# A change to a kernel

A Trainium2 kernel in raw Bass. Each change is traced through the code before it is run; then its result is given, and at the end why.

## The inputs

From the reference program:

~~~python
D_MODEL = 2048
BATCH = 1
SEQ = 256
DEPTH = 1
CHUNK = 64
D_MIX = D_MODEL
HEAD_DIM = 128
LRU_HEADS = 6
D_LRU = LRU_HEADS * HEAD_DIM
CONV_A = 4
LRU_C = 8.0
CONV_GROUPS = 4
D_CONV = CONV_GROUPS * HEAD_DIM
CONV_B = 3
SB_HEADS = 6
D_SB = SB_HEADS * HEAD_DIM
Q_BLOCK = 128
IN_SPLIT_SIZES = (D_LRU, D_LRU, D_CONV, D_CONV, D_CONV, D_SB, D_SB, D_SB)
D_IN = 2 * D_LRU + 3 * D_CONV + 3 * D_SB
N_GROUPS = 4
EXPERTS_PER_GROUP = 8
N_EXPERTS = N_GROUPS * EXPERTS_PER_GROUP
TOP_K = 2
D_EXPERT = 512
ROW_BLOCK = 128
EPS = 1e-6
kernel_name = 'hymba_style_rglru_shortconv_stickbreak_hiermoe'
_drawn_inputs = setup_inputs
def setup_inputs(seed: int = 0) -> dict:
    key = jax.random.key(seed)
    ks = jax.random.split(key, 24)
    f32 = jnp.float32
    nrm = lambda k, shape, sc: jax.random.normal(k, shape, f32) * sc
    u = jax.random.uniform(ks[9], (DEPTH, D_LRU), f32, minval=0.9, maxval=0.999)
    sig = u ** (1.0 / LRU_C)
    lam = jnp.log(sig) - jnp.log1p(-sig)
    return {
        'x': jax.random.normal(ks[0], (BATCH, SEQ, D_MODEL), f32),
        'norm_mix': 1.0 + nrm(ks[1], (DEPTH, D_MODEL), 0.1),
        'w_in': nrm(ks[2], (DEPTH, D_MODEL, D_IN), D_MODEL ** -0.5),
        'conv_a_w': nrm(ks[3], (DEPTH, CONV_A, D_LRU), CONV_A ** -0.5),
        'conv_a_b': nrm(ks[4], (DEPTH, D_LRU), 0.02),
        'lru_wa': nrm(ks[5], (DEPTH, LRU_HEADS, HEAD_DIM, HEAD_DIM), HEAD_DIM ** -0.5),
        'lru_ba': nrm(ks[6], (DEPTH, D_LRU), 0.02),
        'lru_wx': nrm(ks[7], (DEPTH, LRU_HEADS, HEAD_DIM, HEAD_DIM), HEAD_DIM ** -0.5),
        'lru_bx': nrm(ks[8], (DEPTH, D_LRU), 0.02),
        'lru_lam': lam,
        'conv_b_w': nrm(ks[10], (DEPTH, CONV_B, D_CONV), CONV_B ** -0.5),
        'q_norm': 1.0 + nrm(ks[11], (DEPTH, HEAD_DIM), 0.1),
        'k_norm': 1.0 + nrm(ks[12], (DEPTH, HEAD_DIM), 0.1),
        'mix_norm': 1.0 + nrm(ks[13], (DEPTH, D_MIX), 0.1),
        'w_out': nrm(ks[14], (DEPTH, D_MIX, D_MODEL), D_MIX ** -0.5),
        'norm_ffn': 1.0 + nrm(ks[15], (DEPTH, D_MODEL), 0.1),
        'w_router_group': nrm(ks[16], (DEPTH, D_MODEL, N_GROUPS), D_MODEL ** -0.5),
        'b_router_group': nrm(ks[17], (DEPTH, N_GROUPS), 0.01),
        'w_router_expert': nrm(ks[18], (DEPTH, D_MODEL, N_EXPERTS), D_MODEL ** -0.5),
        'b_router_expert': nrm(ks[19], (DEPTH, N_EXPERTS), 0.01),
        'w_gate': nrm(ks[20], (DEPTH, N_EXPERTS, D_MODEL, D_EXPERT), D_MODEL ** -0.5),
        'w_up': nrm(ks[21], (DEPTH, N_EXPERTS, D_MODEL, D_EXPERT), D_MODEL ** -0.5),
        'w_down': nrm(ks[22], (DEPTH, N_EXPERTS, D_EXPERT, D_MODEL), D_EXPERT ** -0.5),
    }
def setup_inputs(seed=0):
    import zlib
    import numpy as np
    out = dict(_drawn_inputs(seed))
    spreads = {}
    factors = {'lru_ba': 8.0, 'lru_bx': 8.0, 'b_router_group': 8.0, 'b_router_expert': 4.225}
    for name, (base, spread) in spreads.items():
        noise = np.random.default_rng([zlib.crc32(name.encode()), seed]).standard_normal(out[name].shape)
        drawn = base * np.exp(spread * noise) if base else spread * noise
        out[name] = __import__('jax').numpy.asarray(drawn.astype(out[name].dtype))
    for name, factor in factors.items():
        out[name] = (out[name] * factor).astype(out[name].dtype)
    return out
~~~

## The kernel

This version passes the check below. Parts that the changes do not touch are left out, as marked.

~~~python
from contextlib import ExitStack
import numpy as np
import concourse.bass as bass
from concourse import mybir
F32 = mybir.dt.float32
F32R = mybir.dt.float32r
BF16 = mybir.dt.bfloat16
I32 = mybir.dt.int32
ALU = mybir.AluOpType
ACT = mybir.ActivationFunctionType
AX = mybir.AxisListType.X
P = 128
# ... lines 13 to 15 left out
def hymba_layer(nc, x, norm_mix, w_in, conv_a_w, conv_a_b, lru_wa, lru_ba, lru_wx, lru_bx, lru_lam,
                conv_b_w, q_norm, k_norm, mix_norm, w_out, norm_ffn, w_router_group, b_router_group,
                w_router_expert, b_router_expert, w_gate, w_up, w_down, out):
    _, SEQ, D = x.shape
    TILES = SEQ // P
    KC = D // P
# ... lines 22 to 26 left out
    NE = w_router_expert.shape[2]
    EG = NE // NG
    F = w_gate.shape[3]
    FC = F // P
    assert (TILES, KC, FC, HA, HB, HC) == (2, 16, 4, 6, 4, 6)
    PW = 256
    PIECE = KC * PW * 4
    MIX_RING, MOE_RING = 4, 8
# ... lines 35 to 43 left out
    N_OUT = D // PW
# ... lines 45 to 47 left out
    PARTS = 6
    SLOTS = 32
    QI = 4
    QUADS = NE // QI
    XQ = 4
# ... lines 53 to 58 stand in the diff
    w_out_p = w_out[0].rearrange("(c p) n -> p c n", p=P)
    w_gate_p = w_gate[0].rearrange("e (p c) f -> e p c f", c=KC)
    w_up_p = w_up[0].rearrange("e (p c) f -> e p c f", c=KC)
    w_down_p = w_down[0].rearrange("e (p c) n -> e p c n", c=FC)
    with ExitStack() as ctx:
        def sem(name):
            return ctx.enter_context(nc.semaphore(name))
        base = 16512
        def at(name, shape, dt, offset):
            return nc.alloc_sbuf_tensor_at(name, [P] + shape, dt, offset=base + offset)
        o_proj = 6 * PIECE + TILES * D * 4 + 2 * KC * SEQ * 4
# ... lines 70 to 72 left out
        ring = [at(f"ring{i}", [KC * PW], F32, ring_at[i]) for i in range(MOE_RING)]
        o = 6 * PIECE
        x_acc = at("x_acc", [TILES, D], F32, o)
        conv_a = at("conv_a", [HA, SEQ], F32, o)
        lru_u = at("lru_u", [HA, SEQ], F32, o + HA * SEQ * 4)
        o += TILES * D * 4
        hT = at("hT", [KC, 2, SEQ], F32R, o)
        hT_hi, hT_lo = hT[:, :, 0, :], hT[:, :, 1, :]
# ... lines 81 to 87 stand in the diff
        silu_sb = at("silu_sb", [FC, SLOTS], F32, o + 4096)
# ... lines 89 to 95 stand in the diff
        logitsT = at("logitsT", [SEQ], F32, o + 12288)
        chosen = at("chosen", [TILES, QI, SLOTS], F32, o + 13312)
        o += KC * SEQ * 4
        h_tok = at("h_tok", [TILES, D], F32, o)
        squares_x = at("squares_x", [TILES, D], F32, o + TILES * D * 4)
# ... lines 101 to 113 left out
        cross = at("cross", [NX + QI, NE], F32, o + 6 * SEQ * 4)
        match = at("match", [NX + QI, NE], F32, o + 6 * SEQ * 4 + (NX + QI) * NE * 4)
        o += 12 * SEQ * 4
        ident = at("ident", [P], F32, o)
        ones = at("ones", [P], F32, o + 512)
        w_rt = at("w_rt", [KC, NG + NE], F32, o + 1024)
        o += 1024 + KC * (NG + NE) * 4
        before = at("before", [P], BF16, o)
        ones_b = at("ones_b", [P], BF16, o + 256)
        fold = at("fold", [SLOTS], F32, o + 512)
        iota_s = at("iota_s", [SLOTS], F32, o + 640)
# ... lines 125 to 127 left out
        b_rt = at("b_rt", [NG + NE], F32, o + 1728)
        desc = at("desc", [12], F32, o + 1888)
        iota_e = at("iota_e", [NX + QI + NE], F32, o + 1952)
        tab = at("tab", [2 + NX], I32, o + 2176)
# ... lines 132 to 135 left out
        sel_b = at("sel_b", [TILES, NE], BF16, o + 2528)
# ... lines 137 to 157 left out
        ROUTER_PARS = 16 * 5
        banks = ctx.enter_context(nc.psum_tensor("banks", [P, 8, 512], F32))
        bank = [banks[:, i, :] for i in range(8)]
        AUX = 4
# ... lines 162 to 168 stand in the diff
        consts_ready = sem("consts_ready")
        hi_ready, lo_ready = sem("hi_ready"), sem("lo_ready")
        quarter_used = sem("quarter_used")
        cross_out, proj_free = sem("cross_out"), sem("proj_free")
# ... lines 173 to 196 left out
        x2_perm_ready = sem("x2_perm_ready")
        x2T_full, x2T_ready, x2T_used = sem("x2T_full"), sem("x2T_ready"), sem("x2T_used")
        logitsT_full, logitsT_ready = sem("logitsT_full"), sem("logitsT_ready")
        logits_full, e_ready, sub_ready = sem("logits_full"), sem("e_ready"), sem("sub_ready")
# ... lines 201 to 207 stand in the diff
        comb_full, acc_done = sem("comb_full"), sem("acc_done")
        gath_full, gath_out = sem("gath_full"), sem("gath_out")
        chosen_made, pick_ready, pick_gate_ready = sem("chosen_made"), sem("pick_ready"), sem("pick_gate_ready")
        give_full, give_ready = sem("give_full"), sem("give_ready")
        MOE_ORDER = [6, 7] + [(N_MIX + i) % MIX_RING for i in range(MIX_RING)] + [4, 5]
        MIX_USES = [len(range(i, N_MIX, MIX_RING)) for i in range(MIX_RING)] + [0] * 4
        PER_QUAD = PARTS * QI
        assert PER_QUAD % MOE_RING == 0
        def place_of(k, i):
            return MOE_ORDER[(PARTS * k + i) % MOE_RING]
# ... lines 218 to 229 stand in the diff
        U_LRU = U_Z + HC
        U_WT = U_LRU + HA
        U_PV = U_WT + HC
        U_YC = U_PV + HC // 2
# ... lines 234 to 236 left out
        def aux(u):
            return bank[AUX + u % 4]
# ... lines 239 to 243 left out
            if order[n] < BLK_V:
                return proj[:, order[n]:order[n] + 2, :]
            c0 = (order[n] - BLK_V) * P
            return v_tok[:, :, c0:c0 + PW]
# ... lines 248 to 256 stand in the diff
            for t in range(TILES):
                sp.dma_start(x_acc[:, t, :], x_t[t]).then_inc(x_in[t], 16)
            sp.dma_start(gain_rows[0:KC, :], norm_mix[0].rearrange("(c p) -> c p", p=P)).then_inc(gain_in, 16)
            def parameters():
                sp.wait_ge(consts_ready, 1)
                for r, src in prm_sources:
                    sp.dma_start(prm_rows[r:r + src.shape[0], :], src).then_inc(par_in, 16)
            def router_parameters():
                sp.dma_start(w_rt[:, :, 0:NG], w_router_group[0].rearrange("(c p) g -> p c g", p=P)).then_inc(router_in, 16)
                sp.dma_start(w_rt[:, :, NG:], w_router_expert[0].rearrange("(c p) g -> p c g", p=P)).then_inc(router_in, 16)
                sp.dma_start(b_rt[:, 0:NG], b_router_group.to_broadcast([P, NG])).then_inc(router_in, 16)
                sp.dma_start(b_rt[:, NG:], b_router_expert.to_broadcast([P, NE])).then_inc(router_in, 16)
                sp.dma_start(gain_ffn[:, :], norm_ffn[0].rearrange("(p c) -> p c", c=KC)).then_inc(router_in, 16)
                sp.wait_ge(hT_full, KC // 2)
                sp.dma_start(lru_w[:, 0], lru_wa[0].rearrange("h i j -> i h j")).then_inc(lru_in, 16)
                sp.dma_start(lru_w[:, 1], lru_wx[0].rearrange("h i j -> i h j")).then_inc(lru_in, 16)
            for n in range(N_MIX):
                if n >= MIX_RING:
                    sp.wait_ge(lo_ready, 4 * (n - MIX_RING) + 4)
                dst = ring[n % MIX_RING][:, :].rearrange("p (c n) -> p c n", c=KC)
# ... lines 277 to 280 left out
                if n == 0:
                    for k in range(4):
                        sp.dma_start(dst[:, 4 * k:4 * k + 4, :], src[:, 4 * k:4 * k + 4, :]).then_inc(
                            head_w[k] if k < 3 else piece_in[0], 16)
                else:
                    sp.dma_start(dst, src).then_inc(piece_in[n % MIX_RING], 16)
# ... lines 287 to 290 left out
                if n == N_IN + 1:
                    sp.wait_ge(lru_out, 1)
                    for t in range(TILES):
                        sp.dma_start(x_acc[:, t, :], x_t[t]).then_inc(x_again, 16)
            def quad(q, n_extra=None):
# ... lines 296 to 306 stand in the diff
                        place = place_of(k, i)
                        src = piece_source(i, e)
                        sp.dma_start(ring[place][:, :].rearrange("p (c n) -> p c n", n=src.shape[2]),
                                     src).then_inc(piece_in[place], 16)
                for k in range(QI):
                    if n_extra is None:
                        item_pieces(k, q * QI + k)
                    else:
                        with sp.If(n_extra > (q - QUADS) * QI + k):
# ... lines 316 to 334 stand in the diff
            steps = [0]
            def ordered(ins):
                steps[0] += 1
                ins.then_inc(pool_step, 1)
                pool.wait_ge(pool_step, steps[0])
            pool.memset(ident[:, :], 0.0)
            pool.memset(fold[:, :], 0.0)
# ... lines 342 to 346 left out
            pool.iota(iota_s[:, :], [[1, SLOTS]], base=1, channel_multiplier=0,
                      allow_small_or_imprecise_dtypes=True)
            pool.iota(iota_e[:, 0:NE], [[1, NE]], base=0, channel_multiplier=0,
                      allow_small_or_imprecise_dtypes=True)
            pool.iota(iota_e[:, NE:NE + NX + QI], [[1, NX + QI]], base=0, channel_multiplier=0,
# ... lines 352 to 354 left out
            pool.affine_select(out=ident[:, :], in_=ident[:, :], compare_op=ALU.not_equal, fill=1.0,
                               base=0, pattern=[[-1, P]], channel_multiplier=1)
            for j in range(P // SLOTS):
                pool.affine_select(out=fold[:, :], in_=fold[:, :], compare_op=ALU.not_equal, fill=1.0,
                                   base=-SLOTS * j, pattern=[[-1, SLOTS]], channel_multiplier=1)
                if j + 1 < P // SLOTS:
# ... lines 361 to 364 left out
            for t in range(TILES):
                pool.wait_ge(rstd1_ready, t + 1)
                for k in range(2, 4):
                    d = slice(k * D // 4, (k + 1) * D // 4)
                    pool.tensor_scalar(h_tok[:, t, d], x_acc[:, t, d], ssq[:, t, 2:3], None,
                                       ALU.mult).then_inc(h_late, 1)
            def square_blocks(dst, src, ready):
                pool.tensor_tensor(dst, src, src, ALU.mult).then_inc(ready, 1)
# ... lines 373 to 376 left out
            for b in range(HC // 2):
                z = scores[b][:, 0]
                pool.wait_ge(aux_free, U_Z + 2 * b + 2)
                for part in (z[:, :, 0:P], z[:, :, 2 * P:3 * P]):
                    ins = pool.affine_select(out=part, in_=part, compare_op=ALU.is_gt, fill=MASKED,
# ... lines 382 to 405 left out
            for k in range(N_OUT):
                pool.wait_ge(proj_free, N_IN + k + 1)
                rows = slice(k * PW // KC, (k + 1) * PW // KC)
# ... lines 409 to 413 left out
        def _(act):
# ... lines 415 to 433 left out
            for k in range(2):
                d = slice(k * D // 4, (k + 1) * D // 4)
                act.activation(h_tok[:, 0, d], x_acc[:, 0, d], ACT.Copy, scale=ssq[:, 0, 2:3]).then_inc(h0_ready, 1)
            act.wait_ge(gain_full, 1)
            act.activation(gain_mix[:, :], bank[6][:, 0:KC], ACT.Copy).then_inc(gain_ready, 1)
# ... lines 439 to 447 left out
            def parameters():
                act.wait_ge(aux_full, U_PRM + 1)
                act.activation(prm[:, 0:R_ALL], aux(U_PRM)[:, 0:R_ALL], ACT.Copy).then_inc(aux_free, 1)
# ... lines 451 to 453 left out
            def split_high(n, quarters=range(4)):
                if 0 in quarters and n > 0:
                    act.wait_ge(piece_in[n % MIX_RING], 16 * (n // MIX_RING + 1))
                for k in quarters:
                    g = 4 * n + k
                    if n == 0:
                        act.wait_ge(head_w[k] if k < 3 else piece_in[0], 16)
# ... lines 461 to 464 left out
                    act.activation(w_hi[:, k], src, ACT.Copy).then_inc(hi_ready, 1)
            def empty_projection(n):
                act.wait_ge(quarter_used, 4 * n + 4)
                act.activation(proj_place(n), cross_part(n), ACT.Copy).then_inc(cross_out, 1)
            def stick_scores(b):
                z = scores[b][:, 0]
                act.wait_ge(aux_full, U_Z + 2 * b + 1)
                act.activation(z[:, :, P:3 * P], aux(U_Z + 2 * b)[:, :].rearrange("p (h k) -> p h k", h=2),
                               ACT.Copy, scale=float(P) ** -0.5).then_inc(aux_free, 1)
                act.wait_ge(aux_full, U_Z + 2 * b + 2)
                act.activation(z[:, :, 0:P], aux(U_Z + 2 * b + 1)[:, 0:2 * P].rearrange("p (h k) -> p h k", h=2),
                               ACT.Copy, scale=float(P) ** -0.5).then_inc(aux_free, 1)
# ... lines 477 to 490 left out
            def weights_transposed(h):
                act.wait_ge(aux_full, U_WT + h + 1)
                act.activation(scores[h // 2][:, 1, h % 2, :], aux(U_WT + h)[:, 0:3 * P], ACT.Copy).then_inc(aux_free, 1)
            def attention_out(b):
                act.wait_ge(aux_full, U_PV + b + 1)
                act.activation(proj[:, BLK_Q + 2 * b:BLK_Q + 2 * b + 2, :],
                               aux(U_PV + b)[:, :].rearrange("p (h k) -> p h k", h=2), ACT.Copy).then_inc(aux_free, 1)
# ... lines 498 to 622 left out
            act.wait_ge(sub_ready, 1)
            act.activation(small[:, 0:TILES * NG], small[:, 0:TILES * NG], ACT.Exp).then_inc(e_ready, 1)
            act.wait_ge(sub_ready, 2)
            act.activation(small[:, TILES * NG:2 * TILES * NG], small[:, TILES * NG:2 * TILES * NG], ACT.Exp).then_inc(e_ready, 1)
# ... lines 627 to 649 stand in the diff
                    else:
# ... lines 651 to 658 stand in the diff
                with act.Fori(QUADS, QUADS + XQ) as q:
                    with act.If(n_extra > (q - QUADS) * QI):
                        quad(q, n_extra)
        @block.vector
        def _(dve):
# ... lines 664 to 668 left out
            def token_rstd(round_):
# ... lines 670 to 674 left out
                ordered(dve.tensor_scalar(w, w, -0.5, 1.5, ALU.mult, ALU.add))
                ordered(dve.tensor_tensor(r, r, w, ALU.mult))
            for t in range(TILES):
                dve.wait_ge(x_in[t], 16)
                part, total, var = ssq[:, t, 4:6], ssq[:, t, 0:1], ssq[:, t, 1:2]
                r, w = ssq[:, t, 2:3], ssq[:, t, 3:4]
                ordered(dve.scalar_tensor_tensor(squares_x[:, t, HEAD_ACT[t]:], x_acc[:, t, HEAD_ACT[t]:], 1.0,
                                                 x_acc[:, t, HEAD_ACT[t]:], ALU.mult, ALU.mult, accum_out=part[:, 1:2]))
                dve.wait_ge(ssq_ready, t + 1)
                dve.tensor_tensor(total, part[:, 0:1], part[:, 1:2], ALU.add).then_inc((head_sum, var_ready)[t], 1)
                dve.wait_ge((head_sum, var_ready)[t], 1)
                ordered(dve.tensor_scalar(var, total, 1.0 / D, EPS, ALU.mult, ALU.add))
# ... lines 687 to 690 left out
                dve.scalar_tensor_tensor(r, w, 1.5, r, ALU.add, ALU.mult).then_inc(rstd1_ready, 1)
                dve.wait_ge(rstd1_ready, t + 1)
            for k in range(2):
                d = slice(k * D // 4, (k + 1) * D // 4)
                dve.tensor_scalar(h_tok[:, 1, d], x_acc[:, 1, d], ssq[:, 1, 2:3], None, ALU.mult).then_inc(h1_ready, 1)
            def hT_low(quarter):
                if quarter == 0:
                    dve.wait_ge(gain_ready, 1)
                for j in (2 * quarter, 2 * quarter + 1):
                    dve.wait_ge(hT_hi_ready, j + 1)
                    for c in range(2):
                        ins = dve.scalar_tensor_tensor(hT_lo[:, 2 * j + c, :], bank[j][:, c * SEQ:(c + 1) * SEQ],
# ... lines 703 to 728 left out
            def add_projection(n):
                dve.wait_ge(cross_out, n + 1)
                dve.tensor_tensor(proj_place(n), proj_place(n), main_part(n), ALU.add).then_inc(proj_free, 1)
# ... lines 732 to 792 left out
            def residual(k):
# ... lines 794 to 796 left out
                dst = x_acc[:, :, k * PW:(k + 1) * PW]
                ordered(dve.tensor_tensor(dst, dst, main_part(N_IN + k), ALU.add))
                dve.tensor_tensor(dst, dst, cross_part(N_IN + k), ALU.add).then_inc(proj_free, 1)
            y_, w_ = proj[:, BLK_XA:BLK_XA + HA, :], conv_a[:, :, :]
            for n in range(N_MIX):
# ... lines 802 to 835 left out
                if n == 15:
# ... lines 837 to 839 left out
                    dve.scalar_tensor_tensor(w_, w_, 1.0, y_, ALU.add, ALU.mult).then_inc(expm1_ready, 1)
# ... lines 841 to 866 left out
            dve.tensor_scalar(ssq[:, :, 1:2], ssq[:, :, 0:1], 1.0 / D, EPS, ALU.mult, ALU.add).then_inc(var_ready, 1)
# ... lines 868 to 870 left out
            dve.tensor_copy(logitsT[0:NG + NE, :], bank[AUX + 2][0:NG + NE, 0:SEQ]).then_inc(logitsT_ready, 1)
# ... lines 872 to 939 left out
            def choose(q, mark):
                r = rank_item[:, :, bass.ds(q * QI, QI)]
                for t in range(TILES):
                    ins = dve.tensor_tensor(chosen[:, t], r[:, t].unsqueeze(2).to_broadcast([P, QI, SLOTS]),
                                            iota_s[:, :].unsqueeze(1).to_broadcast([P, QI, SLOTS]), ALU.is_equal)
                ins.then_inc(chosen_made, 1)
                dve.wait_ge(chosen_made, mark)
                for t in range(TILES):
                    ins = dve.tensor_scalar(pick[:, t], chosen[:, t], ssq[:, t, 2:3], None, ALU.mult)
                ins.then_inc(pick_ready, 1)
            def choose_gates(q):
                g = gate_item[:, :, bass.ds(q * QI, QI)]
                for t in range(TILES):
                    ins = dve.tensor_tensor(pick_gate[:, t], chosen[:, t],
                                            g[:, t].unsqueeze(2).to_broadcast([P, QI, SLOTS]), ALU.mult)
                ins.then_inc(pick_gate_ready, 1)
            choose(0, 1)
# ... lines 957 to 960 left out
            ordered(dve.tensor_tensor(one1, one1, one2, ALU.add))
            ordered(dve.tensor_tensor(gate_item[:, :, 0:NE].rearrange("p t (g j) -> p t g j", g=NG), over_e(g_one),
                                      one1, ALU.mult))
            choose_gates(0)
            M = NX + QI
            it = iota_e[:, NE:NE + M]
            by_item = it.unsqueeze(2).to_broadcast([P, M, NE])
            def by_expert(a):
                return a.unsqueeze(1).to_broadcast([P, M, NE])
            mt, cr = match[:, :, :], cross[:, :, :]
            def count_further_items():
                ordered(dve.tensor_scalar(incl, cnt, float(SLOTS), None, ALU.is_gt))
                for k in range(2, SEQ // SLOTS):
                    ordered(dve.scalar_tensor_tensor(incl, cnt, float(SLOTS * k), incl, ALU.is_gt, ALU.add))
                ordered(dve.tensor_copy(excl, incl))
                ordered(dve.tensor_tensor_scan(incl, excl, excl, 0.0, ALU.add, ALU.max))
# ... lines 977 to 980 left out
            def fill_table():
                ordered(dve.tensor_tensor(cr, mt, by_expert(iota_e[:, 0:NE]), ALU.mult))
                dve.tensor_reduce(ntab[:, 2:2 + M], cr, AX, ALU.add)
                ordered(dve.tensor_copy(ntab[:, 0:1], incl[:, NE - 1:NE]))
                ordered(dve.tensor_scalar(ntab[:, 1:2], ntab[:, 0:1], 0.0, float(QUADS - 1), ALU.is_gt, ALU.add))
                for k in range(1, XQ):
                    ordered(dve.scalar_tensor_tensor(ntab[:, 1:2], ntab[:, 0:1], float(QI * k), ntab[:, 1:2],
                                                     ALU.is_gt, ALU.add))
                dve.tensor_copy(tab[:, :], ntab[:, 0:2 + NX]).then_inc(table_ready, 1)
            def rank_further_items(t):
                ordered(dve.tensor_tensor(cr, by_item, by_expert(excl), ALU.subtract))
                ordered(dve.tensor_scalar(cr, cr, -float(SLOTS), -float(SLOTS), ALU.mult, ALU.add))
                ordered(dve.tensor_tensor(cr, cr, by_expert(rank_item[:, t, 0:NE]), ALU.add))
                ordered(dve.tensor_tensor(cr, cr, mt, ALU.mult))
                ordered(dve.tensor_reduce(rank_item[:, t, NE:NE + M], cr, AX, ALU.add))
                ordered(dve.tensor_tensor(cr, mt, by_expert(gate_item[:, t, 0:NE]), ALU.mult))
                ordered(dve.tensor_reduce(gate_item[:, t, NE:NE + M], cr, AX, ALU.add))
            further = [count_further_items, fill_table, lambda: rank_further_items(0), lambda: rank_further_items(1)]
# ... lines 999 to 1060 stand in the diff
                for _ in range(n):
                    pe.matmul(scratch[:, 0:P], ident[:, :], ident[:, :], start=True, stop=True)
            pe.wait_ge(consts_ready, 2)
            keep_clock(bank[7], 14)
            pe.wait_ge(gain_in, 16)
            pe.transpose(bank[6][:, 0:KC], gain_rows[0:KC, :], ident[0:KC, 0:KC]).then_inc(gain_full, 1)
            def transpose_h(t, k):
# ... lines 1068 to 1071 left out
                for j in (2 * k, 2 * k + 1):
                    for c in range(2):
                        ins = pe.transpose(bank[j][:, c * SEQ + t * P:c * SEQ + (t + 1) * P],
                                           h_tok[:, t, (2 * j + c) * P:(2 * j + c + 1) * P], ident[:, :])
                    if t == 1:
                        ins.then_inc(hT_full, 1)
            for k in range(2):
                transpose_h(0, k)
                keep_clock(bank[7], 2)
# ... lines 1081 to 1083 left out
            def piece(n, parity, kind):
                if not (isinstance(n, int) and n < 2):
                    pe.wait_ge(proj_free, n - 1)
                for k in range(4):
                    if isinstance(n, int) and n == 0 and k < 2:
# ... lines 1089 to 1091 left out
                    if isinstance(n, int) and n == 0:
                        pe.wait_ge(hT_ready, 2 * k + 2)
                    if isinstance(n, int) and n == N_IN - 1 and k == 1:
                        yb_sums(0)
                    if isinstance(n, int) and n == N_IN:
# ... lines 1097 to 1099 left out
                    for cc in range(4):
                        c = 4 * k + cc
                        for b in range(2):
                            dst = bank[2 * parity + b]
                            cols = slice(b * P, (b + 1) * P)
                            w_c, a_c = w_split[:, k, cc], (y_parts if kind == "y" else hT)[:, c]
                            stationary, moving = (w_c, a_c) if kind == "w" else (a_c, w_c)
                            pe.matmul(dst[:, 0:2 * PW], stationary[:, 0, cols], moving.rearrange("p s n -> p (s n)"),
                                      start=(k == 0 and cc == 0), stop=False)
                            ins = pe.matmul(dst[:, PW:2 * PW], stationary[:, 1, cols], moving[:, 0, :],
                                            start=False, stop=(k == 3 and cc == 3))
# ... lines 1111 to 1128 left out
            pe.transpose(aux(U_PRM)[:, 0:P], prm_rows[:, :], ident[:, :]).then_inc(aux_full, 1)
# ... lines 1130 to 1176 left out
            for b in range(HC // 2):
                for hh in range(2):
# ... lines 1179 to 1181 left out
                    dst = use(U_PV + b)
# ... lines 1183 to 1196 left out
            NR = NG + NE
            logits_bank = bank[AUX + 2]
            def transpose_x2(k):
# ... lines 1200 to 1204 left out
                for c in range(2):
                    for t in range(TILES):
                        ins = pe.transpose(bank[AUX + k % 2][:, c * SEQ + t * P:c * SEQ + (t + 1) * P],
                                           x_acc[:, t, (2 * k + c) * P:(2 * k + c + 1) * P], ident[:, :])
# ... lines 1209 to 1226 left out
            for t in range(TILES):
                ins = pe.transpose(bank[AUX + 3][:, t * NR:(t + 1) * NR], logitsT[0:NR, t * P:(t + 1) * P],
                                   ident[0:NR, 0:NR])
            ins.then_inc(logits_full, 1)
            keep_clock(bank[0], 20)
            pe.wait_ge(sel_ready, 1)
            pe.matmul(bank[5][:, 0:NE], before[:, :], sel_b[:, 0, :], start=True, stop=True)
            pe.matmul(bank[5][:, NE:2 * NE], ones_b[:, :], sel_b[:, 0, :], start=True, stop=False)
            pe.matmul(bank[5][:, NE:2 * NE], before[:, :], sel_b[:, 1, :], start=False, stop=True)
            pe.matmul(bank[5][:, 2 * NE:3 * NE], ones_b[:, :], sel_b[:, 0, :], start=True, stop=False)
            pe.matmul(bank[5][:, 2 * NE:3 * NE], ones_b[:, :], sel_b[:, 1, :], start=False, stop=True).then_inc(rank_full, 1)
            keep_clock(bank[0], 10)
# ... lines 1239 to 1315 stand in the diff
                            ins = pe.matmul(b_down[SLOTS * n:SLOTS * (n + 1), :], hidT[:, f, :],
# ... lines 1317 to 1345 stand in the diff
                with pe.Fori(QUADS, QUADS + XQ) as q:
                    with pe.If(n_extra > (q - QUADS) * QI):
                        quad(q, n_extra)
_INS = ['x', 'norm_mix', 'w_in', 'conv_a_w', 'conv_a_b', 'lru_wa', 'lru_ba', 'lru_wx', 'lru_bx', 'lru_lam',
# ... lines 1350 to 1364 left out
~~~

## The check

Each version is built for the chip and then run in the instruction-level simulator with its race detector on. The run must end, and the outputs must be finite and agree with the reference within bounds. A version can fail by a data race, a semaphore race, a deadlock, NaN or inf, wrong values, a read of memory that it has not written, or a refusal by the build. The simulator fills memory that was never written with NaN and refuses most reads of bytes that still belong to an earlier tile. The race detector takes semaphore waits and drains, with what follows from them, as order. Queue order serves between TensorE's matmuls and transposes, except in the row-tile case below; on another engine it does not order a compute instruction's write after an earlier compute instruction's read, whatever the distance. It also counts as data races, when nothing orders them, two engines on one PSUM bank and 32-partition quadrant, reads included; two matmuls from different row tiles of one tiling mode into one bank and quadrant; and two Pool instructions in which different Q7 cores both read or both write the same 16 partitions, the cores being counted from each operand's start partition. A wait on an engine's compute instruction covers its earlier compute instructions. Most reads of SBUF or PSUM bytes last written under another tensor's name are refused, padding included.

## Change 1, to the kernel above

~~~diff
--- before.py
+++ after.py
@@ -53,6 +53,7 @@
     NX = XQ * QI
     NI = NE + NX + QI
     H = KC // 2
+    DB = D // 4
     x_t = x[0].rearrange("(t p) d -> t p d", p=P)
     out_t = out[0].rearrange("(t p) d -> t p d", p=P)
     w_in_p = w_in[0].rearrange("(c p) n -> p c n", p=P)
@@ -81,7 +82,8 @@
         y_parts = at("y_parts", [KC, 2, SEQ], F32R, o)
         y_hi, y_lo = y_parts[:, :, 0, :], y_parts[:, :, 1, :]
         x_exp = at("x_exp", [KC, QI * SLOTS], F32, o)
-        y_exp = at("y_exp", [D], F32, o + 8192)
+        y_item = at("y_item", [2, DB], F32, o + 8192)
+        give = at("give", [2, TILES, P], F32, o + 12288)
         o += KC * SEQ * 4
         gate_sb = at("gate_sb", [F], F32, o)
         up_sb = at("up_sb", [F], F32, o + 2048)
@@ -89,7 +91,6 @@
         hidT = at("hidT", [FC, SLOTS], F32, o + 4608)
         pick = at("pick", [TILES, QI, SLOTS], F32, o + 5120)
         pick_gate = at("pick_gate", [TILES, QI, SLOTS], F32, o + 6144)
-        give = at("give", [TILES, P], F32, o + 7168)
         rank_item = at("rank_item", [TILES, NI], F32, o + 8192)
         gate_item = at("gate_item", [TILES, NI], F32, o + 8704)
         small = at("small", [640], F32, o + 9216)
@@ -162,7 +163,7 @@
         HEAD_ACT = (D // 2, D // 2 + D // 8)
         b_gate, b_up, b_fold = bank[0], bank[1], bank[2]
         b_down = bank[3]
-        b_gath, b_comb = [bank[4], bank[5]], [bank[6], bank[7]]
+        b_gath, b_up_fold, b_comb = [bank[4], bank[5]], bank[4], bank[4:8]
         x_in, par_in, router_in = [sem(f"x_in{t}") for t in range(TILES)], sem("par_in"), sem("router_in")
         lru_in, x_again, out_done = sem("lru_in"), sem("x_again"), sem("out_done")
         piece_in = [sem(f"piece_in{i}") for i in range(MOE_RING)]
@@ -201,7 +202,7 @@
         sel_ready, rank_full = sem("sel_ready"), sem("rank_full")
         table_ready = sem("table_ready")
         piece_used = sem("piece_used")
-        fold_full = sem("fold_full")
+        gate_folded, fold_full, further_done = sem("gate_folded"), sem("fold_full"), sem("further_done")
         gate_out, up_out = sem("gate_out"), sem("up_out")
         silu_ready, hid_ready = sem("silu_ready"), sem("hid_ready")
         y_out_act, y_out_dve = sem("y_out_act"), sem("y_out_dve")
@@ -218,12 +219,20 @@
         def piece_count(q, k, i):
             rounds = (PARTS * k + i) // MOE_RING + 1 + MIX_USES[place_of(k, i)]
             return q * (16 * PER_QUAD // MOE_RING) + 16 * rounds
+        def half_place(q, k, part, h):
+            return place_of(k, (part + 2 * h) if part < 2 else 4 + h)
+        def half_landed(q, k, part, h):
+            return piece_count(q, k, (part + 2 * h) if part < 2 else 4 + h)
+        def half_order(q):
+            return [(0, 0), (1, 0), (0, 1), (1, 1)]
         def piece_source(i, e):
             if i < 4:
                 return (w_gate_p, w_up_p)[i % 2][e][:, (i // 2) * H:(i // 2 + 1) * H, :]
             return w_down_p[e][:, (i - 4) * (FC // 2):(i - 3) * (FC // 2), :]
-        def out_block(b):
-            return b // 2 % 2, 2 * (b // 4) + b % 2
+        def first_quad(q):
+            return isinstance(q, int) and q == 0
+        def closing_quad(q):
+            return isinstance(q, int) and q == QUADS - 1
         U_PRM = 0
         U_QK = 1
         U_Z = U_QK + HC
@@ -248,9 +257,6 @@
         def y_block(c):
             return BLK_GA + c if c < HA + HB else BLK_Q + c - HA - HB
         Y_RUNS = {3: [(3, 12, 16)], 0: [(5, 0, 4)], 1: [(7, 4, 8)], 2: [(3, 10, 12), (8, 8, 10)]}
-        DB = D // 4
-        def y_cols(k, n):
-            return y_exp[SLOTS * k:SLOTS * (k + 1), n * DB:(n + 1) * DB]
         block = ctx.enter_context(nc.Block())
         @block.sync
         def _(sp):
@@ -296,11 +302,11 @@
                 def item_pieces(k, e):
                     for i in range(PARTS):
                         m = PARTS * k + i
-                        if isinstance(q, int) and m < 2:
+                        if first_quad(q) and m < 2:
                             sp.wait_ge(y_split, 4)
-                        elif isinstance(q, int) and m < 6:
+                        elif first_quad(q) and m < 6:
                             sp.wait_ge(lo_ready, 4 * (N_MIX - 6 + m) + 4)
-                        elif isinstance(q, int) and m < 8:
+                        elif first_quad(q) and m < 8:
                             sp.wait_ge(quarter_used, 4 * N_MIX)
                         else:
                             sp.wait_ge(piece_used, q * PER_QUAD + (m - MOE_RING + 1))
@@ -316,19 +322,20 @@
                             item_pieces(k, sp.value_load(tab[0:1, bass.ds((q - QUADS) * QI + (k + 2), 1)],
                                                          min_val=0, max_val=NE - 1))
             quad(0)
-            with sp.Fori(1, QUADS) as q:
+            with sp.Fori(1, QUADS - 1) as q:
                 quad(q)
+            quad(QUADS - 1)
             sp.wait_ge(table_ready, 1)
             n_extra = sp.value_load(tab[0:1, 0:1], min_val=0, max_val=NX - 1)
-            last_quad = sp.value_load(tab[0:1, 1:2], min_val=0, max_val=QUADS + XQ - 1)
             with sp.If(n_extra > 0):
                 with sp.Fori(QUADS, QUADS + XQ) as q:
                     with sp.If(n_extra > (q - QUADS) * QI):
                         quad(q, n_extra)
+                sp.wait_ge(further_done, 1)
             for b in range(8):
-                t, n = out_block(b)
-                sp.wait_ge(acc_done, last_quad * 8 + (b + 1))
-                sp.dma_start(out_t[t][:, n * 512:(n + 1) * 512], x_acc[:, t, n * 512:(n + 1) * 512]).then_inc(out_done, 16)
+                t, n = b // 4, b % 4
+                sp.wait_ge(acc_done, (NE - 1) * 8 + (b + 1))
+                sp.dma_start(out_t[t][:, n * DB:(n + 1) * DB], x_acc[:, t, n * DB:(n + 1) * DB]).then_inc(out_done, 16)
             sp.wait_ge(out_done, 16 * 8)
         @block.gpsimd
         def _(pool):
@@ -627,23 +634,24 @@
             load_table(ACT.Silu)
             def item_step(q, k):
                 i = q * QI + k
-                act.wait_ge(piece_used, i * PARTS + 3)
-                if not (isinstance(q, int) and i == 0):
+                begins = first_quad(q) and k == 0
+                act.wait_ge(piece_used, i * PARTS + half_order(q).index((0, 1)) + 1)
+                if not begins:
                     act.wait_ge(fold_full, i)
                 act.activation(gate_sb[:, :], b_gate[:, :], ACT.Copy).then_inc(gate_out, 1)
-                act.wait_ge(fold_full, i + 1)
-                if not (isinstance(q, int) and i == 0):
+                act.wait_ge(gate_folded, i + 1)
+                if not begins:
                     act.wait_ge(hid_ready, i)
                 act.activation(silu_sb[:, :, :], b_fold[:, 0:P].rearrange("p (f s) -> p f s", f=FC),
                                ACT.Silu).then_inc(silu_ready, 1)
+                act.wait_ge(give_full, i + 1)
+                if not (first_quad(q) and k < 2):
+                    act.wait_ge(comb_full, (i - 1) * 8)
+                act.activation(give[:, k % 2], b_fold[:, 2 * P:4 * P].rearrange("p (t s) -> p t s", t=TILES),
+                               ACT.Copy).then_inc(give_ready, 1)
                 act.wait_ge(piece_used, i * PARTS + 6)
-                for n in range(2):
-                    ins = act.activation(y_cols(k, n), b_down[SLOTS * n:SLOTS * (n + 1), :], ACT.Copy)
-                ins.then_inc(y_out_act, 1)
+                act.activation(y_item[0:P // 2, k % 2, :], b_down[0:P // 2, :], ACT.Copy).then_inc(y_out_act, 1)
             def quad(q, n_extra=None):
-                act.wait_ge(give_full, q + 1)
-                act.activation(give[:, :, :], b_fold[:, 2 * P:4 * P].rearrange("p (t s) -> p t s", t=TILES),
-                               ACT.Copy).then_inc(give_ready, 1)
                 for k in range(QI):
                     if n_extra is None:
                         item_step(q, k)
@@ -651,8 +659,9 @@
                         with act.If(n_extra > (q - QUADS) * QI + k):
                             item_step(q, k)
             quad(0)
-            with act.Fori(1, QUADS) as q:
+            with act.Fori(1, QUADS - 1) as q:
                 quad(q)
+            quad(QUADS - 1)
             act.wait_ge(table_ready, 1)
             n_extra = act.value_load(tab[0:1, 0:1], min_val=0, max_val=NX - 1)
             with act.If(n_extra > 0):
@@ -999,62 +1008,70 @@
             def gather_out(q):
                 for b in range(4):
                     dve.wait_ge(gath_full, q * 4 + (b + 1))
-                    if not isinstance(q, int) and b == 0:
+                    if not first_quad(q) and b == 0:
                         dve.wait_ge(piece_used, q * PER_QUAD - 2)
                     dve.tensor_tensor(x_exp[:, 4 * b:4 * b + 4, :],
                                       b_gath[b % 2][:, :].rearrange("p (c s) -> p c s", c=4),
                                       gain_ffn[:, 4 * b:4 * b + 4].unsqueeze(2).to_broadcast([P, 4, P]),
                                       ALU.mult).then_inc(gath_out, 1)
-            def accumulate(q, h):
-                for b in range(4 * h, 4 * h + 4):
-                    t, n = out_block(b)
-                    dve.wait_ge(comb_full, q * 8 + (b + 1))
-                    dst = x_acc[:, t, n * 512:(n + 1) * 512]
-                    dve.tensor_tensor(dst, dst, b_comb[b % 2][:, :], ALU.add).then_inc(acc_done, 1)
+            def accumulate(i, t):
+                for n in range(4):
+                    dve.wait_ge(comb_full, i * 8 + (4 * t + n + 1))
+                    dst = x_acc[:, t, n * DB:(n + 1) * DB]
+                    dve.tensor_tensor(dst, dst, b_comb[n][:, :], ALU.add).then_inc(acc_done, 1)
             def item_step(q, k, further_quad=False):
                 i = q * QI + k
-                first = isinstance(q, int) and i == 0
+                begins = first_quad(q) and k == 0
+                if not begins and not further_quad:
+                    accumulate(i - 1, 0)
+                    accumulate(i - 1, 1)
                 dve.wait_ge(piece_used, i * PARTS + 4)
-                if not first:
+                if not begins:
                     dve.wait_ge(fold_full, i)
                 dve.tensor_copy(up_sb[:, :], b_up[:, :]).then_inc(up_out, 1)
                 dve.wait_ge(silu_ready, i + 1)
-                if not first:
+                if not begins:
                     dve.wait_ge(piece_used, i * PARTS)
+                dve.wait_ge(fold_full, i + 1)
                 dve.tensor_tensor(hidT[:, :, :], silu_sb[:, :, :],
-                                  b_fold[:, P:2 * P].rearrange("p (f s) -> p f s", f=FC),
+                                  b_up_fold[:, 0:P].rearrange("p (f s) -> p f s", f=FC),
                                   ALU.mult).then_inc(hid_ready, 1)
                 dve.wait_ge(piece_used, i * PARTS + 6)
-                for n in range(2, 4):
-                    ins = dve.tensor_copy(y_cols(k, n), b_down[SLOTS * n:SLOTS * (n + 1), :])
-                ins.then_inc(y_out_dve, 1)
-                if k == QI - 1 and not further_quad:
-                    accumulate(q, 0)
-                    accumulate(q, 1)
+                dve.tensor_copy(y_item[P // 2:P, k % 2, :], b_down[P // 2:P, :]).then_inc(y_out_dve, 1)
+                if further_quad:
+                    accumulate(i, 0)
+                    accumulate(i, 1)
             def quad(q, n_extra=None):
+                if n_extra is not None:
+                    dve.wait_ge(give_full, q * QI)
+                    choose(q, q + 1)
+                    choose_gates(q)
                 gather_out(q)
-                dve.wait_ge(give_full, q + 1)
-                choose(q + 1, q + 2)
-                choose_gates(q + 1)
+                if n_extra is None and not closing_quad(q):
+                    choose(q + 1, q + 2)
                 for k in range(QI):
                     if n_extra is None:
                         item_step(q, k)
-                        if isinstance(q, int):
+                        if first_quad(q):
                             further[k]()
                     else:
                         with dve.If(n_extra > (q - QUADS) * QI + k):
                             item_step(q, k, True)
-                if n_extra is not None:
-                    accumulate(q, 0)
-                    accumulate(q, 1)
+                if n_extra is None and not closing_quad(q):
+                    dve.wait_ge(give_full, (q + 1) * QI)
+                    choose_gates(q + 1)
             quad(0)
-            with dve.Fori(1, QUADS) as q:
+            with dve.Fori(1, QUADS - 1) as q:
                 quad(q)
+            quad(QUADS - 1)
+            accumulate(NE - 1, 0)
+            accumulate(NE - 1, 1)
             n_extra = dve.value_load(tab[0:1, 0:1], min_val=0, max_val=NX - 1)
             with dve.If(n_extra > 0):
                 with dve.Fori(QUADS, QUADS + XQ) as q:
                     with dve.If(n_extra > (q - QUADS) * QI):
                         quad(q, n_extra)
+                dve.tensor_copy(hidT[:, 0, 0:1], silu_sb[:, 0, 0:1]).then_inc(further_done, 1)
         @block.tensor
         def _(pe):
             def keep_clock(scratch, n):
@@ -1239,77 +1256,95 @@
             def outputs_written(i):
                 pe.wait_ge(y_out_act, i)
                 pe.wait_ge(y_out_dve, i)
-            def combine(q, h):
-                for b in range(4 * h, 4 * h + 4):
-                    if not (isinstance(q, int) and b < 2):
-                        pe.wait_ge(acc_done, q * 8 + (b - 1))
-                    t, n = out_block(b)
-                    pe.matmul(b_comb[b % 2][:, :], give[:, t, :], y_exp[:, n * 512:(n + 1) * 512],
+            def combine(i, t, par):
+                outputs_written(i + 1)
+                pe.wait_ge(give_ready, i + 1)
+                for n in range(4):
+                    if t == 1:
+                        pe.wait_ge(acc_done, i * 8 + n + 1)
+                    elif not (isinstance(i, int) and i == 0):
+                        pe.wait_ge(acc_done, i * 8 + n - 3)
+                    rows = slice(SLOTS * n, SLOTS * (n + 1))
+                    pe.matmul(b_comb[n][:, :], give[rows, par, t, :], y_item[rows, par, :],
                               start=True, stop=True).then_inc(comb_full, 1)
-            def gather(q, blocks=range(4)):
-                if isinstance(q, int):
+            def gather(q, blocks=range(4), further_quad=False):
+                if first_quad(q):
                     pe.wait_ge(x2_perm_ready, N_OUT)
                 pe.wait_ge(pick_ready, q + 1)
+                if not first_quad(q):
+                    pe.wait_ge(acc_done, (q * QI - (0 if further_quad else 1)) * 8)
                 for b in blocks:
-                    if not (isinstance(q, int) and b < 2):
+                    if not (first_quad(q) and b < 2):
                         pe.wait_ge(gath_out, q * 4 + (b - 1))
                     for c in range(4):
                         for t in range(TILES):
                             ins = pe.matmul(b_gath[b % 2][:, c * P:(c + 1) * P], x2_perm[:, t, 4 * b + c, :],
                                             pick[:, t].rearrange("p i s -> p (i s)"), start=(t == 0), stop=(t == 1))
                     ins.then_inc(gath_full, 1)
-            def transpose_gates(q):
-                pe.wait_ge(pick_gate_ready, q + 1)
-                if not isinstance(q, int):
-                    pe.wait_ge(give_ready, q)
-                    pe.wait_ge(hid_ready, q * QI)
-                for t in range(TILES):
-                    ins = pe.transpose(b_fold[:, (2 + t) * P:(3 + t) * P],
-                                       pick_gate[:, t].rearrange("p i s -> p (i s)"), ident[:, :])
-                ins.then_inc(give_full, 1)
             def item_step(q, k, further_quad=False):
                 i = q * QI + k
-                first = isinstance(q, int) and i == 0
+                begins = first_quad(q) and k == 0
+                ends = closing_quad(q) and k == QI - 1
+                defers = not begins and not further_quad
                 cols = slice(SLOTS * k, SLOTS * (k + 1))
-                for p in range(4):
-                    if first and p == 2:
+                def fold_part(part, to):
+                    for f in range(FC):
+                        ins = pe.matmul(to[:, f * SLOTS:(f + 1) * SLOTS],
+                                        part[:, :].rearrange("p (k f) -> p f k", f=FC)[:, f, :], fold[:, :],
+                                        start=True, stop=True)
+                    return ins
+                for step, (part, h) in enumerate(half_order(q)):
+                    if begins and step == 2:
                         gather(q, range(2, 4))
-                        transpose_gates(q)
-                    weights = ring[place_of(k, p)]
-                    pe.wait_ge(piece_in[place_of(k, p)], piece_count(q, k, p))
-                    dst = (b_gate, b_up)[p % 2]
-                    if p < 2 and not first:
-                        pe.wait_ge((gate_out, up_out)[p], i)
+                    weights = ring[half_place(q, k, part, h)]
+                    pe.wait_ge(piece_in[half_place(q, k, part, h)], half_landed(q, k, part, h))
+                    dst = (b_gate, b_up)[part]
+                    if h == 0 and not begins:
+                        pe.wait_ge((gate_out, up_out)[part], i)
                     for cc in range(H):
-                        c = (p // 2) * H + cc
+                        c = h * H + cc
                         j = c % 4
-                        if k == 0 and p % 2 == 0 and j == 0:
+                        if k == 0 and part == 0 and j == 0:
                             pe.wait_ge(gath_out, q * 4 + (c // 4 + 1))
                         ins = pe.matmul(dst[SLOTS * j:SLOTS * (j + 1), :], x_exp[:, c, cols],
                                         weights[:, cc * F:(cc + 1) * F], start=(c < 4), stop=(c >= KC - 4))
                     ins.then_inc(piece_used, 1)
-                if k == QI - 1:
-                    keep_clock(bank[5], 5)
-                pe.wait_ge(gate_out, i + 1)
+                    if step == 0 and defers:
+                        if k == 0:
+                            pe.wait_ge(gath_out, q * 4 + 4)
+                        combine(i - 1, 0, (k - 1) % 2)
+                    if step == 2 and defers:
+                        combine(i - 1, 1, (k - 1) % 2)
+                    if (part, h) == (0, 1):
+                        pe.wait_ge(pick_gate_ready, q + 1)
+                        if not begins:
+                            pe.wait_ge(hid_ready, i)
+                            pe.wait_ge(give_ready, i)
+                        for t in range(TILES):
+                            for n in range(4):
+                                ins = pe.matmul(b_fold[SLOTS * n:SLOTS * (n + 1), (2 + t) * P:(3 + t) * P],
+                                                pick_gate[:, t, k, :], ident[:, :], start=True, stop=True)
+                        ins.then_inc(give_full, 1)
+                        pe.wait_ge(gate_out, i + 1)
+                        fold_part(gate_sb, b_fold).then_inc(gate_folded, 1)
                 pe.wait_ge(up_out, i + 1)
-                if not first:
-                    pe.wait_ge(hid_ready, i)
+                if defers:
+                    pe.wait_ge(acc_done, i * 8 - 3)
+                elif further_quad:
+                    pe.wait_ge(acc_done, i * 8)
                 if k == 0:
-                    pe.wait_ge(give_ready, q + 1)
-                for m, part in enumerate((gate_sb, up_sb)):
-                    for f in range(FC):
-                        ins = pe.matmul(b_fold[:, m * P + f * SLOTS:m * P + (f + 1) * SLOTS],
-                                        part[:, :].rearrange("p (k f) -> p f k", f=FC)[:, f, :], fold[:, :],
-                                        start=True, stop=True)
-                ins.then_inc(fold_full, 1)
-                if k == QI - 1:
-                    keep_clock(bank[5], 6)
+                    pe.wait_ge(gath_out, q * 4 + 4)
+                fold_part(up_sb, b_up_fold).then_inc(fold_full, 1)
+                if ends:
+                    keep_clock(b_up, 3)
                 pe.wait_ge(hid_ready, i + 1)
-                if not first:
+                if not begins:
                     outputs_written(i)
                 for h in range(2):
-                    weights = ring[place_of(k, 4 + h)]
-                    pe.wait_ge(piece_in[place_of(k, 4 + h)], piece_count(q, k, 4 + h))
+                    weights = ring[half_place(q, k, 2, h)]
+                    if ends and h == 1:
+                        keep_clock(b_up, 6)
+                    pe.wait_ge(piece_in[half_place(q, k, 2, h)], half_landed(q, k, 2, h))
                     for ff in range(FC // 2):
                         f = h * (FC // 2) + ff
                         for n in range(4):
@@ -1317,29 +1352,26 @@
                                             weights[:, ff * D + n * DB:ff * D + (n + 1) * DB],
                                             start=(f == 0), stop=(f == FC - 1))
                     ins.then_inc(piece_used, 1)
-                if k == QI - 1 or further_quad:
-                    outputs_written(i + 1)
-                if k == QI - 1 and not further_quad:
-                    combine(q, 0)
-                    combine(q, 1)
+                if further_quad:
+                    combine(i, 0, k % 2)
+                    combine(i, 1, k % 2)
             def quad(q, n_extra=None):
-                if isinstance(q, int):
+                if first_quad(q):
                     gather(q, range(2))
                 else:
-                    gather(q)
-                    transpose_gates(q)
+                    gather(q, further_quad=n_extra is not None)
                 for k in range(QI):
                     if n_extra is None:
                         item_step(q, k)
                     else:
                         with pe.If(n_extra > (q - QUADS) * QI + k):
                             item_step(q, k, True)
-                if n_extra is not None:
-                    combine(q, 0)
-                    combine(q, 1)
             quad(0)
-            with pe.Fori(1, QUADS) as q:
+            with pe.Fori(1, QUADS - 1) as q:
                 quad(q)
+            quad(QUADS - 1)
+            combine(NE - 1, 0, 1)
+            combine(NE - 1, 1, 1)
             pe.wait_ge(table_ready, 1)
             n_extra = pe.value_load(tab[0:1, 0:1], min_val=0, max_val=NX - 1)
             with pe.If(n_extra > 0):
~~~

### Trace

1. The hunks in order.
- `DB` moves up.
- `y_exp` becomes `y_item` [2,512] at o+8192, and `give` becomes [2,2,128] at o+12288.
- `b_up_fold` is bank 4 and `b_comb` is banks 4 to 7; `b_gath` stays on 4 and 5.
- Semaphores `gate_folded` and `further_done` are new.
- `half_place`, `half_order`, `first_quad` and `closing_quad` are new.
- SP: quad 7 is unrolled, and the output wait is `(NE - 1) * 8 + (b + 1)` plus `further_done`.
- ACT: waits are regrouped, `give` is copied per item, and one half of `y_item` is written.
- DVE: accumulation is per item and deferred, and `choose` and `choose_gates` move.
- PE: combine is per item with K=32 row slices, gates are transposed by matmul, and the gate and up folds are split.

2. Space. `x_exp` takes 16·128·4 = 8192 bytes, `y_item` runs from 8192 to 12288, and `give` from 12288 to 14336. The old `y_exp` reached 16384, so nothing grows. ACT writes `y_item[0:64]`, DVE writes `y_item[64:128]`, and ACT writes all of `give` on 128 partitions. Both are written before combine reads them, behind `outputs_written(i + 1)` and `give_ready`.

3. Piece order. `part + 2 * h` over `half_order` gives 0,1,2,3, and `4 + h` gives 4,5. That matches `piece_source` and the SP's load order, so the ring counts hold. ACT's index of (0,1) is 2, so it waits for 6i+3, when both gate halves are done. DVE waits for 6i+4 for up.

4. Arithmetic of the new combine. The gate matmul has stationary `pick_gate[:, t, k, :]` (128 tokens × 32 slots) and moving identity. It gives 32 slots × 128 tokens, repeated in four quadrants. Down rows 32n hold columns n·512, so `give[rows]` and `y_item[rows]` give a [128,512] result in bank 4+n. `x_acc[:, t, n * DB...]` receives it. The values agree with the old sum, taken one item at a time. K=32 slices start at 0/32/64/96, which the Trainium skill's TensorE page lists as row tile positions.

5. Could row tiles collide? In the combine, row tile n writes only bank 4+n, for t=0 and t=1 alike. Gather and up fold use all 128 rows, and their use of banks 4 and 5 is separated by semaphores through DVE (step 7). `comb_full` is incremented from different row tiles. The Trainium skill's TensorE page states that matmuls start and end in program order, so the counts name the right matmul.

6. Bank 2: can PE write while ACT reads? Item i: gates, `give_full`, wait `gate_out`, gate fold, `gate_folded`. ACT reads for silu only after `gate_folded` i+1, and reads for `give` after that in its queue. The next write to bank 2 waits `hid_ready` and `give_ready` at the next item's count, so both reads are over. DVE no longer reads bank 2.

7. Bank 4 by hand.
- Item 0: up fold waits `gath_out` 4. DVE reads it behind `fold_full` 1, and PE waits `hid_ready` 1.
- Item 1: combine(0,0) waits for item 0's outputs, which follow the hid read on DVE. Combine(0,1) waits `acc_done` 1 to 4. Up fold waits 1·8−3 = 5, which is t=1, n=0, the last reader of bank 4.
- Item 4 (quad 1): gather waits `acc_done` (4−1)·8 = 24, items 0 to 2. Combine(3,0) waits `gath_out` 8 and, for n=0, 3·8−3 = 21. Banks 4 and 5 are therefore emptied of gathers first.
- Item 31: the same form, then combine(31) follows quad 7, and DVE accumulates 31 after its own quad 7.
Each transfer is ordered.

8. Does the deferral deadlock? DVE at item i first accumulates i−1. PE at item i issues combine(i−1,0) after step 0, and its t=1 waits for the t=0 accumulations, which DVE performs at that point. PE then finishes step 3, which DVE's 6i+4 needs. At a quad border gather needs items up to 4q−2 accumulated, which happens at the head of DVE's item 4q−1. `gather_out` needs `piece_used` 24q−2, already passed before the down pieces. The cycle does not exist.

9. `chosen` is rewritten by `choose(q + 1)` after `choose_gates(q)` read it on DVE, where queue order is not enough. Does a wait cover it? In quad 0, `gath_full` 3 comes from a gather block that waited `gath_out` 1, a DVE instruction later than `choose_gates(0)`. DVE waits for `gath_full` 4 before `choose(1, 2)`, so the read is covered. Later quads repeat the pattern at 4q+1. `pick` is free after `gath_full` 4q+4. `pick_gate` is rewritten only after `give_full` (q+1)·4. `pick_gate_ready` counts q+1 in each case.

10. Double buffers. `give[:, k % 2]` at item i waits `comb_full` (i−1)·8, so item i−2's combines are finished; items 0 and 1 skip it rightly. `y_item[k % 2]` follows `piece_used` 6i+6, issued after combine(i−1), so combine(i−2) is over. Bank 3 reads by ACT and DVE use different quadrants, and the next down waits for both.

11. `x_acc` on DVE reads what the earlier item wrote. Combine t=0 waits `acc_done` 8i+n−3, and t=1 waits 8i+n+1, so the `comb_full` wait carries the earlier accumulation's completion.

12. `gate_sb`, `up_sb`, `hidT`. ACT rewrites `gate_sb` after `fold_full` i, later than that item's gate fold. DVE rewrites `up_sb` after the same. `hidT` waits 6i, so earlier down matmuls are finished. `keep_clock(b_up, 3)` runs after `up_out` i+1; the next use of bank 1 is PE again.

13. Further quads. At q=8 DVE waits `give_full` 32, then `choose(8, 9)`; the count of `chosen_made` was 8 after `choose(7, 8)`. PE's gather waits `acc_done` 256, supplied by accumulate(31). At q=9 `give_full` 36 exists because entry requires n_extra > 4. Up fold waits 8i, and combine and accumulate belong to the same item. The final `hidT` copy comes after the last `piece_used` wait, so no PE read is open.

14. SP output. Block b = 4t+n matches the accumulation order, and 248+b+1 names item 31's own block. With further items, `further_done` follows all accumulations. Removing `last_quad` leaves `tab[1]` unused, harmlessly. Unrolled q=7 gives integers to conditions now tested by `first_quad`, so quad 7 keeps its waits.

15. Weighing. No fault has been found. The riskiest access is the up fold into bank 4, shared by gather, combine and DVE; `pe.wait_ge(acc_done, i * 8 - 3)` closes it, with `gath_out` at k = 0. The remaining doubt is how the detector treats the K=32 row tiles, which target separate banks. The forecast is a pass.

Verdict before the run: it passes the check (chance of passing: 80 in 100).

### Result

The version passed the check.

## Why change 1 passed

A near version failed with a data race:

~~~text
PsumBankConflict: PSUM bank conflict (core 0): Activation READ(banks) and the earlier PE WRITE(banks) both use PSUM bank 2, partitions 0-31, and nothing orders them: the earlier instruction is PE instruction #2140 and engine Activation is only synchronized with PE instructions through #2135.
Prior Instruction I-5740 :  PE Matmult out=[dt.float32@banks_set+1408:[[4096, 32], [1, 128]]] in=[dt.float32@ident_92_set:[[128, 128], [1, 128]], dt.float32@pick_gate_71_set+128:[[256, 128], [1, 32]]] start_tensor_calc=True stop_tensor_calc=True tile_size=(128, 32) tile_position=(0, 0) 
[cut]
~~~

From that version to this one:

~~~diff
--- before.py
+++ after.py
@@ -1317,10 +1317,8 @@
                         combine(i - 1, 1, (k - 1) % 2)
                     if (part, h) == (0, 1):
-                        pe.wait_ge(gate_out, i + 1)
+                        pe.wait_ge(pick_gate_ready, q + 1)
                         if not begins:
                             pe.wait_ge(hid_ready, i)
                             pe.wait_ge(give_ready, i)
-                        fold_part(gate_sb, b_fold).then_inc(gate_folded, 1)
-                        pe.wait_ge(pick_gate_ready, q + 1)
                         for t in range(TILES):
                             for n in range(4):
@@ -1328,4 +1326,6 @@
                                                 pick_gate[:, t, k, :], ident[:, :], start=True, stop=True)
                         ins.then_inc(give_full, 1)
+                        pe.wait_ge(gate_out, i + 1)
+                        fold_part(gate_sb, b_fold).then_inc(gate_folded, 1)
                 pe.wait_ge(up_out, i + 1)
                 if defers:
~~~

The weakest place is PSUM bank 2, `b_fold`. In one item PE writes it twice, with the gate matmuls into columns `(2 + t) * P` and with the gate fold into columns 0 to 127, while ACT reads it for silu and again for `give`.

The rule is in the check's statement and the PSUM skill page: two engines may not use one bank and 32-partition quadrant unordered, even at disjoint columns.

In the passing version the gate matmuls come first, then `pe.wait_ge(gate_out, i + 1)` and `fold_part(gate_sb, b_fold).then_inc(gate_folded, 1)`. ACT's `act.wait_ge(gate_folded, i + 1)` therefore also covers the earlier gate matmuls, because a wait on an engine's compute instruction covers its earlier compute instructions. `hid_ready` and `give_ready` hold the next item's writes until ACT's reads have ended.

The near version issued the fold, with its `gate_folded` increment, before the gate matmuls. ACT's silu read could then start while those were still writing. The message shows this: an Activation read of bank 2 against PE instruction #2140, a matmul of `pick_gate` with `ident`, while Activation was synchronized only through #2135. That the read is the silu one is likely; the message does not print it.

The trace in hindsight. The forecast was right. Step 6 decided it: it lists gates, `give_full`, `gate_out`, gate fold, `gate_folded` in order and has ACT read only after `gate_folded`, the order the near version lacked. It did not say that this wait is what covers the gate matmuls against silu.

Step 13 gives `acc_done` 256 for q=8, and that is right, (32 − 0)·8 = 256. The other numbers recounted, 3·8−3 = 21 and 24q−2, stand as well.

The pass settles step 15's doubt about the K=32 row tiles for the simulator's detector, not for the chip.

To carry over. When one PSUM bank and 32-partition quadrant takes two groups of matmuls and another engine reads it, check that the semaphore the first read waits on is incremented after both groups, or that the second group waits until that read has ended, even where their columns are disjoint.
